# Depthwise convolution: PSUM placement of the two accumulation chains, and the emission timing of the tap line and the midway mean

A Trainium2 kernel in Tile, reviewed for correctness before it was run.

## The reference

~~~python
import math
import jax, jax.numpy as jnp
from jax import lax
import numpy as np
D_MODEL = 2048
BATCH = 1
SEQ = 256
DEPTH = 2
N_MIXERS = 2
ATT_GROUPS = ((128, 1), (512, 4), (2048, 16))
N_GROUPS = len(ATT_GROUPS)
HEAD_DIM = 128
HEADS_PER_GROUP = D_MODEL // HEAD_DIM
ATT_WIDTH = HEADS_PER_GROUP * HEAD_DIM
A_IN_COLS = 3 * N_GROUPS * ATT_WIDTH + ATT_WIDTH
BLOCK = 128
N_BUCKETS = 32
MAX_DISTANCE = 2048
CONV_WIDTH = 31
CONV_CH = D_MODEL
B_IN_COLS = 3 * CONV_CH
EPS = 1e-6
N_A = (DEPTH + 1) // 2
N_B = DEPTH // 2
kernel_name = "hybrid_dilated_attn_conformer_conv"
def _rmsnorm(x, g):
    xf = x.astype(jnp.float32)
    y = xf * lax.rsqrt(jnp.mean(xf * xf, axis=-1, keepdims=True) + EPS) * g.astype(jnp.float32)
    return y.astype(x.dtype)
def _head_rms(t, g):
    tf = t.astype(jnp.float32)
    return tf * lax.rsqrt(jnp.mean(tf * tf, axis=-1, keepdims=True) + EPS) * g.astype(jnp.float32)
def _t5_bucket(dist):
    max_exact = N_BUCKETS // 2
    is_small = dist < max_exact
    ratio = jnp.log(jnp.maximum(dist, 1).astype(jnp.float32) / max_exact) / math.log(MAX_DISTANCE / max_exact)
    large = max_exact + (ratio * (N_BUCKETS - max_exact)).astype(jnp.int32)
    large = jnp.minimum(large, N_BUCKETS - 1)
    return jnp.where(is_small, dist, large)
def _dilated_window_attention(q, k, v, bias_table, window, dilation):
    B, S, H, Dh = q.shape
    steps = window // dilation
    L = S // dilation
    Lp = -(-L // BLOCK) * BLOCK
    nb = Lp // BLOCK
    def gather(t):
        t = t.reshape(B, L, dilation, H, Dh).transpose(0, 2, 1, 3, 4).reshape(B * dilation, L, H, Dh)
        t = jnp.pad(t, ((0, 0), (0, Lp - L), (0, 0), (0, 0)))
        return t.reshape(B * dilation, nb, BLOCK, H, Dh)
    def with_prev(t):
        prev = jnp.pad(t[:, :-1], ((0, 0), (1, 0), (0, 0), (0, 0), (0, 0)))
        return jnp.concatenate([prev, t], axis=2)
    qb = gather(q)
    kk = with_prev(gather(k))
    vv = with_prev(gather(v))
    s = jnp.einsum('bnqhd,bnkhd->bnhqk', qb, kk) * (Dh ** -0.5)
    qi = jnp.arange(BLOCK)[:, None] + BLOCK
    kj = jnp.arange(2 * BLOCK)[None, :]
    step = qi - kj
    in_window = (step >= 0) & (step <= steps)
    bucket = _t5_bucket(jnp.maximum(step, 0) * dilation)
    bias = bias_table.astype(jnp.float32)[bucket].transpose(2, 0, 1)
    blk_ok = (jnp.arange(nb)[:, None, None] > 0) | (kj[None] >= BLOCK)
    mask = in_window[None] & blk_ok
    s = jnp.where(mask[None, :, None], s + bias[None, None], -jnp.inf)
    m = jnp.max(s, axis=-1, keepdims=True)
    p = jnp.exp(s - m)
    l = jnp.sum(p, axis=-1, keepdims=True)
    o = jnp.einsum('bnhqk,bnkhd->bnqhd', p / l, vv)
    lse = (m + jnp.log(l))[..., 0].transpose(0, 1, 3, 2)
    o = o.reshape(B * dilation, Lp, H, Dh)[:, :L]
    o = o.reshape(B, dilation, L, H, Dh).transpose(0, 2, 1, 3, 4).reshape(B, S, H, Dh)
    lse = lse.reshape(B * dilation, Lp, H)[:, :L]
    lse = lse.reshape(B, dilation, L, H).transpose(0, 2, 1, 3).reshape(B, S, H)
    return o, lse
def _mixer_a(h, w_in, q_gain, k_gain, w_out, rel_bias):
    B, S, _ = h.shape
    proj = h @ w_in
    qkv = proj[..., :3 * N_GROUPS * ATT_WIDTH].reshape(B, S, N_GROUPS, 3, HEADS_PER_GROUP, HEAD_DIM)
    z = proj[..., 3 * N_GROUPS * ATT_WIDTH:]
    outs, lses = [], []
    for g, (window, dilation) in enumerate(ATT_GROUPS):
        q = _head_rms(qkv[:, :, g, 0], q_gain[g])
        k = _head_rms(qkv[:, :, g, 1], k_gain[g])
        v = qkv[:, :, g, 2].astype(jnp.float32)
        table = rel_bias[:, g * HEADS_PER_GROUP:(g + 1) * HEADS_PER_GROUP]
        o, lse = _dilated_window_attention(q, k, v, table, window, dilation)
        outs.append(o)
        lses.append(lse)
    w = jax.nn.softmax(jnp.stack(lses, axis=0), axis=0)
    o = jnp.sum(w[..., None] * jnp.stack(outs, axis=0), axis=0)
    y = o.reshape(B, S, ATT_WIDTH) * jax.nn.silu(z.astype(jnp.float32))
    return y.astype(h.dtype) @ w_out
def _mixer_b(h, w_in, b_in, conv_w, conv_b, ln_g, ln_b, w_out, b_out):
    proj = h @ w_in + b_in
    a, ga, z = jnp.split(proj, 3, axis=-1)
    u = a * jax.nn.sigmoid(ga)
    u = lax.conv_general_dilated(
        u, conv_w[:, None, :].astype(u.dtype), window_strides=(1,),
        padding=((CONV_WIDTH - 1, 0),), dimension_numbers=('NWC', 'WIO', 'NWC'),
        feature_group_count=CONV_CH) + conv_b
    uf = u.astype(jnp.float32)
    mu = jnp.mean(uf, axis=-1, keepdims=True)
    var = jnp.mean(jnp.square(uf - mu), axis=-1, keepdims=True)
    uf = (uf - mu) * lax.rsqrt(var + EPS) * ln_g.astype(jnp.float32) + ln_b.astype(jnp.float32)
    y = jax.nn.silu(uf) * jax.nn.silu(z.astype(jnp.float32))
    return y.astype(h.dtype) @ w_out + b_out
def setup_inputs(seed: int = 0) -> dict:
    key = jax.random.key(seed)
    ks = jax.random.split(key, 16)
    f32 = jnp.float32
    nrm = lambda k, shape, scale: jax.random.normal(k, shape, f32) * scale
    return {
        "x": nrm(ks[0], (BATCH, SEQ, D_MODEL), 1.0),
        "norm_g": 1.0 + nrm(ks[1], (DEPTH, D_MODEL), 0.02),
        "rel_bias": nrm(ks[2], (N_BUCKETS, N_GROUPS * HEADS_PER_GROUP), 0.3),
        "a_w_in": nrm(ks[3], (N_A, D_MODEL, A_IN_COLS), D_MODEL ** -0.5),
        "a_q_gain": 1.0 + nrm(ks[4], (N_A, N_GROUPS, HEAD_DIM), 0.02),
        "a_k_gain": 1.0 + nrm(ks[5], (N_A, N_GROUPS, HEAD_DIM), 0.02),
        "a_w_out": nrm(ks[6], (N_A, ATT_WIDTH, D_MODEL), ATT_WIDTH ** -0.5),
        "b_w_in": nrm(ks[7], (N_B, D_MODEL, B_IN_COLS), D_MODEL ** -0.5),
        "b_b_in": nrm(ks[8], (N_B, B_IN_COLS), 0.02),
        "b_conv_w": nrm(ks[9], (N_B, CONV_WIDTH, CONV_CH), CONV_WIDTH ** -0.5),
        "b_conv_b": nrm(ks[10], (N_B, CONV_CH), 0.02),
        "b_ln_g": 1.0 + nrm(ks[11], (N_B, CONV_CH), 0.02),
        "b_ln_b": nrm(ks[12], (N_B, CONV_CH), 0.02),
        "b_w_out": nrm(ks[13], (N_B, CONV_CH, D_MODEL), CONV_CH ** -0.5),
        "b_b_out": nrm(ks[14], (N_B, D_MODEL), 0.02),
    }
def reference(x, norm_g, rel_bias, a_w_in, a_q_gain, a_k_gain, a_w_out,
              b_w_in, b_b_in, b_conv_w, b_conv_b, b_ln_g, b_ln_b, b_w_out, b_b_out):
    for i in range(DEPTH):
        h = _rmsnorm(x, norm_g[i])
        j = i // N_MIXERS
        if i % N_MIXERS == 0:
            x = x + _mixer_a(h, a_w_in[j], a_q_gain[j], a_k_gain[j], a_w_out[j], rel_bias)
        else:
            x = x + _mixer_b(h, b_w_in[j], b_b_in[j], b_conv_w[j], b_conv_b[j],
                             b_ln_g[j], b_ln_b[j], b_w_out[j], b_b_out[j])
    return x
_drawn_inputs = setup_inputs
def setup_inputs(seed=0):
    import zlib
    import numpy as np
    out = dict(_drawn_inputs(seed))
    spreads = {}
    factors = {'norm_g': 4.993,
     'a_q_gain': 8.0,
     'a_k_gain': 8.0,
     'b_b_in': 5.621,
     'b_conv_b': 11.226,
     'b_ln_g': 28.649,
     'b_ln_b': 28.76,
     'b_b_out': 23.864}
    for name, (base, spread) in spreads.items():
        noise = np.random.default_rng([zlib.crc32(name.encode()), seed]).standard_normal(out[name].shape)
        drawn = base * np.exp(spread * noise) if base else spread * noise
        out[name] = __import__('jax').numpy.asarray(drawn.astype(out[name].dtype))
    for name, factor in factors.items():
        out[name] = (out[name] * factor).astype(out[name].dtype)
    return out
~~~

## The kernel before

This version passed the check below.

~~~python
import math
from contextlib import ExitStack
import numpy as np
import concourse.bass as bass
import concourse.tile as tile
from concourse import mybir
from concourse.masks import make_identity
from concourse._compat import with_exitstack
F32 = mybir.dt.float32
F32R = mybir.dt.float32r
AF = mybir.ActivationFunctionType
ALU = mybir.AluOpType
AX = mybir.AxisListType
P = 128
D = 2048
S = 256
KT = D // P
NH = 16
NG = 3
DILATION = (1, 4, 16)
WINDOW = (128, 512, 2048)
NSET = 8
CG = 5
TAPS = 31
EPS = 1e-6
NEG = -1.0e30
N_BUCKETS = 32
MAX_DISTANCE = 2048
V_G0, V_G1, V_QG, V_KG, V_BIN = 0, 16, 32, 35, 38
V_CB, V_LG, V_LB, V_BO, V_CW = 86, 102, 118, 134, 150
V_N = V_CW + KT * TAPS
V_HEAD = V_BIN
@with_exitstack
def hybrid_kernel(ctx: ExitStack, tc: tile.TileContext, x_perm, x_tok, x_nat, vecs, rel, onehot, maskrow,
                  w_in, w_out, v_in, v_out, b_out, out):
    nc = tc.nc
    cpool = ctx.enter_context(tc.tile_pool(name="cpool", bufs=1))
    wpool = ctx.enter_context(tc.tile_pool(name="wpool", bufs=5))
    bpool = ctx.enter_context(tc.tile_pool(name="bpool", bufs=1))
    dram = ctx.enter_context(tc.tile_pool(name="dram", bufs=1, space=bass.MemoryType.DRAM))
    psum = ctx.enter_context(tc.tile_pool(name="psum", bufs=1, space=bass.MemoryType.PSUM))
    ctx.enter_context(tc.manual_schedule())
    def bank(tag, name, bufs):
        return psum.tile([P, 512], F32, tag=tag, name=name, bufs=bufs)
    turns = {"acc": 0, "t": 0}
    ring = [0, 1, 2, 3]
    def acc_tile(name):
        turns["acc"] += 1
        return bank(f"acc{ring[turns['acc'] % len(ring)]}", name, 1)
    def t_tile(name, i=None):
        if i is None:
            turns["t"] += 1
            i = turns["t"] % 2
        return bank(f"t{i}", name, 1)
    N_A = NSET * CG * 8
    N_WO = N_A + 2 * KT
    N_VI = N_WO + 6 * KT
    N_ALL = N_VI + 2 * KT
    LEAD = 3
    steps = {}
    def at(n, fn, *args):
        steps.setdefault(n, []).append((fn, args))
    NGLU = 8
    NB = 12
    def source(n):
        if n < N_A:
            return w_in[n]
        if n < N_WO:
            return w_out[n - N_A]
        if n < N_VI:
            return v_in[n - N_WO]
        return v_out[n - N_VI]
    def low_engine(n):
        if n < N_WO + 12:
            return nc.gpsimd if N_A + 3 <= n < N_A + 16 else nc.vector
        if n < N_VI - 3:
            return nc.gpsimd
        return nc.vector if n % 3 == 1 else nc.gpsimd
    staged = {}
    def new_chunk(n):
        raw = wpool.tile([P, 1024], F32, tag="raw", name=f"raw{n}")
        hi = wpool.tile([P, 1024], F32R, tag="hi", name=f"hi{n}")
        lo = wpool.tile([P, 1024], F32R, tag="lo", name=f"lo{n}")
        staged[n] = hi, lo
        return raw, hi, lo
    def stage(n):
        raw, hi, lo = new_chunk(n)
        if n < 8:
            xr = load_x(n)
        nc.sync.dma_start(raw, source(n))
        if n < LEAD:
            split_halves(n, raw, hi, lo, xr)
            return
        nc.scalar.copy(hi, raw)
        if n < 8:
            split_x(n, xr)
        low_engine(n).tensor_tensor(lo, raw, hi.bitcast(F32), op=ALU.subtract)
    def split_halves(n, raw, hi, lo, xr):
        for i in range(2):
            sl = slice(i * 512, (i + 1) * 512)
            nc.scalar.copy(hi[:, sl], raw[:, sl])
            x_split(2 * n + i, xr[:, i, :])
            nc.vector.tensor_tensor(lo[:, sl], raw[:, sl], hi[:, sl].bitcast(F32), op=ALU.subtract)
    vec = cpool.tile([P, V_N], F32, name="vec")
    ident = cpool.tile([P, P], F32, name="ident")
    ones = cpool.tile([P, 1], F32, name="ones")
    nhalf = cpool.tile([P, 4], F32, name="nhalf")
    nc.gpsimd.memset(ones, 1.0)
    nc.gpsimd.memset(nhalf, -0.5)
    def rsqrt_mean(dst, src, count, n):
        nc.gpsimd.tensor_scalar(dst, src, 1.0 / count, EPS, op0=ALU.mult, op1=ALU.add)
        nc.gpsimd.tensor_tensor(dst, dst, nhalf[:, :n], op=ALU.pow)
    xh = bpool.tile([P, KT, S], F32R, tag="xh", name="xh")
    xl = bpool.tile([P, KT, S], F32R, tag="xl", name="xl")
    mixed = {}
    def open_mixed():
        mixed["h"] = bpool.tile([P, NH, S], F32R, tag="yh", name="yh")
        mixed["l"] = bpool.tile([P, NH, S], F32R, tag="yl", name="yl")
    ph1 = ExitStack()
    apool = ph1.enter_context(tc.tile_pool(name="apool", bufs=1))
    r0 = cpool.tile([P, 2], F32, name="r0")
    r0h = cpool.tile([P, 2], F32, name="r0h")
    gqk = cpool.tile([P, NG], F32, name="gqk")
    ssx = cpool.tile([P, 2, 2], F32, name="ssx")
    def x_split(k, xr):
        g0 = vec[:, V_G0 + k:V_G0 + k + 1]
        if k == 0:
            nc.vector.tensor_scalar(xh[:, k, :], xr, g0, None, op0=ALU.mult)
        else:
            nc.scalar.activation(xh[:, k, :], xr, AF.Copy, scale=g0)
        nc.vector.scalar_tensor_tensor(xl[:, k, :], xr, g0, xh[:, k, :].bitcast(F32), op0=ALU.mult, op1=ALU.subtract)
    def load_first():
        xr = apool.tile([P, 2, S], F32, tag="sc", name="xr0", bufs=2)
        nc.gpsimd.dma_start(vec[:, :V_HEAD], vecs[:, :V_HEAD])
        raw, hi, lo = new_chunk(0)
        for i in range(2):
            sl = slice(i * 512, (i + 1) * 512)
            nc.sync.dma_start(raw[:, sl], source(0)[:, sl])
            nc.scalar.dma_start(xr[:, i:i + 1], x_perm[:, i:i + 1, :])
        warm_up()
        split_halves(0, raw, hi, lo, xr)
    def load_x(c):
        xr = apool.tile([P, 2, S], F32, tag=("sc", "pr")[c % 2], name=f"xr{c}", bufs=2)
        nc.sync.dma_start(xr, x_perm[:, c * 2:(c + 1) * 2, :])
        return xr
    def split_x(c, xr):
        for i in range(2):
            x_split(c * 2 + i, xr[:, i, :])
    def load_tokens(i):
        if i == 0:
            mixed["x"] = bpool.tile([P, 4, D // 2], F32, tag="yh", name="x_tok")
        nc.sync.dma_start(mixed["x"][:, i, :], x_tok[i])
    def token_squares(i):
        xt = mixed["x"][:, i, :]
        nc.scalar.activation(xt, xt, AF.Square, accum_out=ssx[:, i % 2, i // 2:i // 2 + 1])
    def warm_up():
        ps = t_tile("ps_warm")
        for i in range(20):
            nc.tensor.transpose(ps[:, (i % 4) * P:(i % 4 + 1) * P], ident, ident)
        e = cpool.tile([P, 4], F32, name="e_warm")
        nc.scalar.activation(e, nhalf, AF.Exp)
    def token_sums(ps, c0, src):
        for b in range(2):
            nc.tensor.matmul(ps[:, c0 + b:c0 + b + 1], lhsT=src[:, b * P:(b + 1) * P], rhs=ones, start=True, stop=True)
    for i in range(4):
        at(4 + i, load_tokens, i)
        at(7 + i, token_squares, i)
    def first_norm():
        mixed.clear()
        st = cpool.tile([P, 2], F32, name="st_r0")
        nc.vector.tensor_tensor(st, ssx[:, :, 0], ssx[:, :, 1], op=ALU.add)
        rsqrt_mean(r0, st, D, 2)
        nc.gpsimd.tensor_scalar(r0h, r0, 0.5, 0.0, op0=ALU.mult, op1=ALU.add)
        nc.vector.scalar_tensor_tensor(gqk, vec[:, V_QG:V_QG + NG], P ** -0.5, vec[:, V_KG:V_KG + NG],
                                       op0=ALU.mult, op1=ALU.mult)
        nc.sync.dma_start(vec[:, V_HEAD:], vecs[:, V_HEAD:])
    btab = dram.tile([NH, 4096], F32, name="btab")
    brow = {}
    def bias_load(part):
        if part == 0:
            brow["rb"] = apool.tile([N_BUCKETS, NG * NH], F32, name="rb")
            nc.sync.dma_start(brow["rb"], rel)
            brow["oh"] = bpool.tile([N_BUCKETS, 4096], F32, tag="yl", name="oh")
            nc.sync.dma_start(brow["oh"], onehot)
        else:
            brow["row"] = bpool.tile([NH, 4096], F32, tag="yh", name="row")
            nc.sync.dma_start(brow["row"], bass.AP(tensor=maskrow.tensor, offset=maskrow.offset, ap=[[0, NH], [1, 4096]]))
    def bias_split(f):
        if f == 0:
            brow["hi"] = apool.tile([N_BUCKETS, NG * NH], F32R, name="rb_hi")
            brow["lo"] = apool.tile([N_BUCKETS, NG * NH], F32R, name="rb_lo")
            nc.scalar.copy(brow["hi"], brow["rb"])
            nc.vector.tensor_tensor(brow["lo"], brow["rb"], brow["hi"].bitcast(F32), op=ALU.subtract)
        brow["oh_r"] = apool.tile([N_BUCKETS, 1024], F32R, tag="pp", name=f"oh_r{f}", bufs=1)
        nc.scalar.copy(brow["oh_r"], brow["oh"][:, f * 1024:(f + 1) * 1024])
    def bias_rows(f, half):
        ps = t_tile(f"ps_b{f}_{half}")
        for g, c0, c1 in (((0, 0, 512),), ((1, 0, 256), (2, 256, 512)))[half]:
            for i, part in enumerate(("hi", "lo")):
                nc.tensor.matmul(ps[:NH, c0:c1], lhsT=brow[part][:, g * NH:(g + 1) * NH],
                                 rhs=brow["oh_r"][:, half * 512 + c0:half * 512 + c1], start=i == 0, stop=i == 1)
        row = brow["row"][:, f * 1024 + half * 512:f * 1024 + (half + 1) * 512]
        nc.vector.tensor_tensor(row, ps[:NH, :], row, op=ALU.add)
    def bias_store(f):
        sl = slice(f * 1024, (f + 1) * 1024)
        nc.scalar.dma_start(btab[:, sl], brow["row"][:, sl])
    for i in range(2):
        at(11 + i, bias_load, i)
    for f, e in enumerate((17, 21, 23, 25)):
        at(e - 1, bias_split, f)
        at(e, bias_rows, f, 0)
        at(e + 1, bias_rows, f, 1)
        at(e + 2, bias_store, f)
    biases = {}
    def load_bias(head):
        bt = apool.tile([P, 2, 512], F32, tag="bt", name=f"bt{head}", bufs=2)
        base = btab[:, :]
        for f in range(4):
            src = bass.AP(tensor=base.tensor, offset=base.offset + head * 4096 + f * 1024,
                          ap=[[1, 64], [128, 8], [1, 64]])
            p0 = (f % 2) * 64
            nc.sync.dma_start(bt[p0:p0 + 64, f // 2, :].rearrange("p (s i) -> p s i", s=8), src)
        biases[head] = bt
    acc_a = {}
    def project(n):
        hi, lo = staged.pop(n)
        cg, kc = divmod(n, 8)
        if kc == 0:
            acc_a[cg] = [acc_tile(f"acc{cg}_{b}") for b in range(2)]
        acc = acc_a[cg]
        order = [(b, p) for b in range(2) for p in range(3)]
        if n < 8:
            order.sort(key=lambda x: x[1])
        for i in range(2):
            k = kc * 2 + i
            wh, wl = hi[:, i * 512:(i + 1) * 512], lo[:, i * 512:(i + 1) * 512]
            for b, p in order:
                sl = slice(b * P, (b + 1) * P)
                nc.tensor.matmul(acc[b], lhsT=(xl if p == 1 else xh)[:, k, sl], rhs=wl if p == 2 else wh,
                                 start=k == 0 and p == 0, stop=k == KT - 1 and p == 2)
    class Set:
        pass
    sets = [Set() for _ in range(NSET)]
    for hs in range(NSET):
        sets[hs].qk, sets[hs].qn, sets[hs].rq, sets[hs].pq, sets[hs].pp = {}, {}, {}, {}, {}
        sets[hs].pz, sets[hs].gz = {}, {}
        sets[hs].hs = hs
    def qk_sums(hs, g):
        acc = acc_a[hs * CG + g]
        for b in range(2):
            n = f"{hs}_{g}_{b}"
            sq = apool.tile([P, 4, P], F32, tag="sq", name=f"sq{n}", bufs=2)
            nc.scalar.activation(sq, acc[b].rearrange("p (c d) -> p c d", c=4), AF.Square, scale=r0[:, b:b + 1])
            ss = apool.tile([P, 4], F32, tag="ss", name=f"ss{n}", bufs=2)
            nc.vector.tensor_reduce(ss, sq, op=ALU.add, axis=AX.X)
            rq = apool.tile([P, 4], F32, tag="rq", name=f"rq{n}", bufs=2)
            rsqrt_mean(rq, ss, P, 4)
            nc.gpsimd.tensor_scalar(rq, rq, r0[:, b:b + 1], 0.0, op0=ALU.mult, op1=ALU.add)
            sets[hs].rq[g, b] = rq
    def qk_norm(hs, g):
        acc = acc_a.pop(hs * CG + g)
        for b in range(2):
            qn = apool.tile([P, 4, P], F32, tag="qn", name=f"qn{hs}_{g}_{b}", bufs=2)
            nc.vector.tensor_tensor(qn, acc[b].rearrange("p (c d) -> p c d", c=4),
                                    sets[hs].rq[g, b][:, :, None].to_broadcast([P, 4, P]), op=ALU.mult)
            sets[hs].qn[g, b] = qn
    def qk_turn(hs, g, b):
        ps = t_tile(f"psq{hs}_{g}_{b}").rearrange("p (c d) -> p c d", c=4)
        qn = sets[hs].qn.pop((g, b))
        for c in range(4):
            nc.tensor.transpose(ps[:, c, :], qn[:, c, :], ident)
        sets[hs].pq[g, b] = ps
    def qk_split(hs, g, b):
        if b == 0:
            sets[hs].qk[g] = apool.tile([P, 4, 2, S], F32R, tag="qk", name=f"qk{hs}_{g}", bufs=3)
        qk = sets[hs].qk[g]
        ps = sets[hs].pq.pop((g, b))
        sl = slice(b * P, (b + 1) * P)
        qh, ql, kh, kl = qk[:, 0:2, 0, sl], qk[:, 0:2, 1, sl], qk[:, 2:4, 0, sl], qk[:, 2:4, 1, sl]
        nc.scalar.copy(qh, ps[:, 0:2])
        nc.scalar.activation(kh, ps[:, 2:4], AF.Copy, scale=gqk[:, g:g + 1])
        nc.vector.tensor_tensor(ql, ps[:, 0:2], qh.bitcast(F32), op=ALU.subtract)
        nc.vector.scalar_tensor_tensor(kl, ps[:, 2:4], gqk[:, g:g + 1], kh.bitcast(F32), op0=ALU.mult, op1=ALU.subtract)
    def v_split(hs, part, width):
        acc = acc_a[hs * CG + 3 + part]
        out_ = []
        for b in range(2):
            vh = apool.tile([P, width], F32R, tag=f"vh{part}", name=f"vh{hs}_{part}_{b}", bufs=2)
            vl = apool.tile([P, width], F32R, tag=f"vl{part}", name=f"vl{hs}_{part}_{b}", bufs=2)
            nc.scalar.activation(vh, acc[b][:, :width], AF.Copy, scale=r0[:, b:b + 1])
            nc.vector.scalar_tensor_tensor(vl, acc[b][:, :width], r0[:, b:b + 1], vh.bitcast(F32),
                                           op0=ALU.mult, op1=ALU.subtract)
            out_.append((vh, vl))
        if part == 0:
            sets[hs].v01 = out_
        else:
            sets[hs].v2 = out_
    def z_take(hs):
        acc = acc_a.pop(hs * CG + 4)
        sets[hs].zs = []
        for b in range(2):
            zs = apool.tile([P, S], F32, tag="zs", name=f"zs{hs}_{b}", bufs=2)
            nc.scalar.activation(zs, acc[b][:, 256:512], AF.Copy, scale=r0h[:, b:b + 1])
            sets[hs].zs.append(zs)
    def z_gate(hs, b):
        zs = sets[hs].zs[b]
        e = apool.tile([P, S], F32, tag="e", name=f"e{hs}_{b}", bufs=2)
        nc.scalar.activation(e, zs, AF.Tanh)
        nc.vector.scalar_tensor_tensor(zs, e, 1.0, zs, op0=ALU.add, op1=ALU.mult)
    class Unit:
        pass
    def scores(u):
        sl = slice(u.b * P, (u.b + 1) * P)
        u.ps = bank("s", f"s{u.n}", 1)
        u.py = t_tile(f"sy{u.n}").rearrange("p (g c k) -> p g c k", g=2, c=2)
        q, k = u.set.qk[0][:, u.h], u.set.qk[0][:, 2 + u.h]
        for n, (i, j) in enumerate(((0, 0), (0, 1), (1, 0))):
            nc.tensor.matmul(u.ps[:, :S], lhsT=q[:, i, sl], rhs=k[:, j, :], start=n == 0, stop=n == 2)
        for g in range(2):
            q, k = u.set.qk[1 + g][:, u.h], u.set.qk[1 + g][:, 2 + u.h]
            nc.tensor.matmul(u.py[:, g], lhsT=q[:, 0, sl], rhs=k[:, :, sl], start=True, stop=False, skip_group_check=True)
            nc.tensor.matmul(u.py[:, g, 0, :], lhsT=q[:, 1, sl], rhs=k[:, 0, sl], start=False, stop=True,
                             skip_group_check=True)
    def softmax(u):
        sc = apool.tile([P, 512], F32, tag="sc", name=f"sc{u.n}", bufs=2)
        u.m = apool.tile([P, 4], F32, tag="m", name=f"m{u.n}", bufs=4)
        bias = biases[u.head][:, u.b, :].rearrange("p (s i) -> p s i", s=8)[:, :, ::-1]
        s8 = sc.rearrange("p (s i) -> p s i", s=8)
        s4 = sc[:, S:].rearrange("p (g k) -> p g k", g=2)
        nc.vector.tensor_tensor(s8[:, 0:4], u.ps[:, :S].rearrange("p (s i) -> p s i", s=4), bias[:, 0:4], op=ALU.add)
        nc.vector.tensor_tensor(s8[:, 4:8].rearrange("p (g s) i -> p g s i", g=2),
                                u.py[:, :, 0, :].rearrange("p g (s i) -> p g s i", s=2),
                                bias[:, 4:8].rearrange("p (g s) i -> p g s i", g=2), op=ALU.add)
        nc.vector.tensor_tensor(s4, s4, u.py[:, :, 1, :], op=ALU.add)
        nc.vector.tensor_reduce(u.m[:, 1:2], sc, op=ALU.max, axis=AX.X, negate=True)
        u.pr = apool.tile([P, 4, P], F32, tag="pr", name=f"pr{u.n}", bufs=2)
        nc.scalar.activation(u.pr.rearrange("p a b -> p (a b)"), sc, AF.Exp, bias=u.m[:, 1:2], accum_out=u.m[:, 2:3])
    def weigh(u):
        nc.vector.reciprocal(u.m[:, 3:4], u.m[:, 2:3])
        zs = u.set.zs[u.b][:, u.h * P:(u.h + 1) * P]
        nc.vector.tensor_scalar(zs, zs, u.m[:, 3:4], None, op0=ALU.mult)
    def turn(u):
        u.pt = t_tile(f"pt{u.n}").rearrange("p (c q) -> p c q", c=4)
        for c in range(4):
            nc.tensor.transpose(u.pt[:, c, :], u.pr[:, c, :], ident)
    def split(u):
        if u.b == 0:
            u.set.pp[u.h] = apool.tile([P, 4, 4, P], F32R, tag="pp", name=f"pp{u.n}", bufs=1)
        pp = u.set.pp[u.h]
        hi, lo = pp[:, :, 1 + u.b, :], pp[:, :, 3 * u.b, :]
        nc.scalar.copy(hi, u.pt)
        nc.vector.tensor_tensor(lo, u.pt, hi.bitcast(F32), op=ALU.subtract)
    def values(st, h):
        pp, v01, v2 = st.pp.pop(h), st.v01, st.v2
        st.po = bank("o", f"o{st.hs}_{h}", 1)
        po = st.po
        cs = slice(h * P, (h + 1) * P)
        for i in range(2):
            vh, vl = v01[i]
            nc.tensor.matmul(po, lhsT=vh[:, cs], rhs=pp[:, i, :, :], start=i == 0, stop=False, skip_group_check=True)
            nc.tensor.matmul(po[:, P:3 * P], lhsT=vl[:, cs], rhs=pp[:, i, 1:3, :], start=False, stop=False,
                             skip_group_check=True)
        for b in range(2):
            q0 = (1 + b) * P
            for i, ((vh, vl), col) in enumerate(((v01[b], 2 + h), (v2[b], h))):
                cs = slice(col * P, (col + 1) * P)
                nc.tensor.matmul(po[:, 2 * b * P:2 * (b + 1) * P], lhsT=vh[:, cs], rhs=pp[:, 2 + i, 2 * b:2 * b + 2, :],
                                 start=False, stop=False, skip_group_check=True)
                nc.tensor.matmul(po[:, q0:q0 + P], lhsT=vl[:, cs], rhs=pp[:, 2 + i, 1 + b, :],
                                 start=False, stop=i == 1, skip_group_check=True)
    def gated(st, h):
        po = st.po.rearrange("p (c q) -> p c q", c=4)
        xs = apool.tile([P, 2, P], F32, tag="xs", name=f"xs{st.hs}_{h}", bufs=1)
        st.y = apool.tile([P, 2, P], F32, tag="y", name=f"y{st.hs}_{h}", bufs=2)
        nc.scalar.copy(xs, po[:, 0:4:3, :])
        nc.vector.tensor_tensor(st.y, po[:, 1:3, :], xs, op=ALU.add)
        nc.vector.tensor_tensor(st.y, st.y, st.gz.pop(h), op=ALU.mult)
    def y_split(st, h):
        head = 2 * st.hs + h
        src = st.y.rearrange("p b (f i) -> p (b f) i", f=2)
        if not mixed:
            open_mixed()
        hi = mixed["h"][:, head, :].rearrange("p (i f) -> p f i", f=4)
        lo = mixed["l"][:, head, :].rearrange("p (i f) -> p f i", f=4)
        nc.scalar.copy(hi, src)
        nc.vector.tensor_tensor(lo, src, hi.bitcast(F32), op=ALU.subtract)
    def z_turn(st, h):
        st.pz[h] = t_tile(f"pz{st.hs}_{h}")
        for b in range(2):
            nc.tensor.transpose(st.pz[h][:, b * P:(b + 1) * P], st.zs[b][:, h * P:(h + 1) * P], ident)
    def z_put(st, h):
        st.gz[h] = apool.tile([P, 2, P], F32, tag="gz", name=f"gz{st.hs}_{h}", bufs=2)
        nc.scalar.copy(st.gz[h].rearrange("p b q -> p (b q)"), st.pz.pop(h)[:, :2 * P])
    for hs in range(NSET):
        n0 = hs * CG * 8
        last = hs == NSET - 1
        for h in range(2):
            at(n0 + 34 + 2 * h, load_bias, 2 * hs + h)
        for g in range(NG):
            e = n0 + g * 8 + 7
            if e == 7:
                at(e + 4, first_norm)
                e += 4
            at(e + 1, qk_sums, hs, g)
            at(e + 3, qk_norm, hs, g)
            late = 2 * (hs > 0 and g == 0)
            at(e + late + 4, qk_turn, hs, g, 0)
            at(e + late + 5, qk_split, hs, g, 0)
            at(e + 3 * late // 2 + 5, qk_turn, hs, g, 1)
            at(e + 3 * late // 2 + 6, qk_split, hs, g, 1)
        at(n0 + 32, v_split, hs, 0, 512)
        e = n0 + 39
        at(e + 1 - last, v_split, hs, 1, 256)
        at(e + 1 - last, z_take, hs)
        at(e + 2 + last, z_gate, hs, 0)
        at(e + 3 + 2 * last, z_gate, hs, 1)
        for i in range(4):
            u = Unit()
            u.set, u.h, u.b, u.head, u.n = sets[hs], i // 2, i % 2, 2 * hs + i // 2, f"{hs}_{i}"
            t = e + 1 + 2 * i if last else e + 3 + 3 * i
            for dt, fn in ((0, scores), (1, softmax), (2, weigh), (3, turn), (4, split)):
                at(t + dt, fn, u)
            if u.b == 1:
                at(t + 5, values, sets[hs], u.h)
                if last and u.h == 0:
                    t += 2
                at(t + 4, z_turn, sets[hs], u.h)
                at(t + 5, z_put, sets[hs], u.h)
                at(t + 6 - (last and u.h == 0), gated, sets[hs], u.h)
                at(t + 7 - (last and u.h == 0), y_split, sets[hs], u.h)
    oacc = {}
    def three(acc, xh_, xl_, wh, wl, first, last):
        nc.tensor.matmul(acc, lhsT=xh_, rhs=wh, start=first, stop=False)
        nc.tensor.matmul(acc, lhsT=xl_, rhs=wh, start=False, stop=False)
        nc.tensor.matmul(acc, lhsT=xh_, rhs=wl, start=False, stop=last)
    def pair(accs, hi, lo, kc, mh, ml, blocks_first):
        order = [(i, b) for i in range(2) for b in range(2)]
        if blocks_first:
            order.sort(key=lambda x: x[1])
        for i, b in order:
            k, cs, ts = 2 * kc + i, slice(i * 512, (i + 1) * 512), slice(b * P, (b + 1) * P)
            three(accs[b], mh[:, k, ts], ml[:, k, ts], hi[:, cs], lo[:, cs], k == 0, k == KT - 1)
    def project_out(n, n0, mh, ml, tag):
        hi, lo = staged.pop(n)
        m = n - n0
        if m < KT:
            if m == 0:
                for cg in range(2):
                    oacc[cg] = [acc_tile(f"{tag}{cg}_{b}") for b in range(2)]
            for cg in range(2):
                cs = slice(cg * 512, (cg + 1) * 512)
                for b in range(2):
                    ts = slice(b * P, (b + 1) * P)
                    three(oacc[cg][b], mh[:, m, ts], ml[:, m, ts], hi[:, cs], lo[:, cs], m == 0, m == KT - 1)
            return
        cg, kc = divmod(m, 8)
        if kc == 0:
            oacc[cg] = [acc_tile(f"{tag}{cg}_{b}") for b in range(2)]
        pair(oacc[cg], hi, lo, kc, mh, ml, kc == 7)
    f = Set()
    def load_residual():
        f.x1 = bpool.tile([P, 2, D], F32, tag="xh", name="x1")
        for q in range(4):
            sl = slice(q * 512, (q + 1) * 512)
            at(N_A + 1 + 2 * q, nc.sync.dma_start, f.x1[:, :, sl], x_nat[:, :, sl])
    def open_second():
        ph1.close()
        f.pool = ctx.enter_context(tc.tile_pool(name="fpool", bufs=1))
        f.hh = f.pool.tile([P, KT, S], F32R, name="hh")
        f.hl = f.pool.tile([P, KT, S], F32R, name="hl")
        f.bo = f.pool.tile([P, 2 * D], F32, tag="gate", name="bo")
        f.d = bpool.tile([P, KT, S], F32, tag="xl", name="d")
        f.ss1 = f.pool.tile([P, 2, 4], F32, name="ss1")
        f.mu = f.pool.tile([P, S], F32, name="mu")
        f.sb = f.pool.tile([P, 512], F32, name="sb")
    def residual(cg):
        for b in range(2):
            xs = f.x1[:, b, cg * 512:(cg + 1) * 512]
            nc.vector.tensor_tensor(xs, oacc[cg][b], xs, op=ALU.add)
        oacc.pop(cg)
    def square_sum(cg):
        for b in range(2):
            sq = f.pool.tile([P, 512], F32, tag="ev", name=f"sq1_{cg}_{b}", bufs=4)
            nc.scalar.activation(sq, f.x1[:, b, cg * 512:(cg + 1) * 512], AF.Square, accum_out=f.ss1[:, b, cg:cg + 1])
    def x_turn(q):
        f.pt[q] = t_tile(f"px{q}").rearrange("p (c t) -> p c t", c=2)
        for c in range(2):
            for b in range(2):
                ct = 2 * q + c
                nc.tensor.transpose(f.pt[q][:, c, b * P:(b + 1) * P], f.x1[:, b, ct * P:(ct + 1) * P], ident)
    def h_split(q):
        ps = f.pt.pop(q)
        for c in range(2):
            ct = 2 * q + c
            g1 = vec[:, V_G1 + ct:V_G1 + ct + 1]
            nc.scalar.activation(f.hh[:, ct, :], ps[:, c], AF.Copy, scale=g1)
            nc.vector.scalar_tensor_tensor(f.hl[:, ct, :], ps[:, c], g1, f.hh[:, ct, :].bitcast(F32),
                                           op0=ALU.mult, op1=ALU.subtract)
    f.pt = {}
    at(N_A, load_residual)
    at(N_A + 14, open_second)
    for cg, e in enumerate((N_A + 15, N_A + 15, N_A + 23, N_A + 31)):
        at(e, residual, cg)
        e += 2 * (cg == 1)
        at(e + 1, square_sum, cg)
        for i in range(2):
            at(e + 1 + i, x_turn, 2 * cg + i)
            at(e + 2 + i, h_split, 2 * cg + i)
    def spread(ps, c0, col):
        for b in range(2):
            nc.tensor.matmul(ps[:, c0 + b * P:c0 + (b + 1) * P], lhsT=col[:, b:b + 1].to_broadcast([P, P]), rhs=ident,
                             start=True, stop=True)
    def r1_sums():
        st = f.pool.tile([P, 2], F32, name="st_r1")
        nc.vector.tensor_reduce(st, f.ss1, op=ALU.add, axis=AX.X)
        f.r1 = f.pool.tile([P, 2], F32, name="r1")
        rsqrt_mean(f.r1, st, D, 2)
    def bias_fetch():
        nc.sync.dma_start(f.bo[:, :D], bass.AP(tensor=b_out.tensor, offset=b_out.offset, ap=[[0, P], [1, D]]))
    def bias_add(b):
        nc.vector.tensor_tensor(f.x1[:, b, :], f.x1[:, b, :], f.bo[:, :D], op=ALU.add)
        if b == 1:
            f.gate = f.pool.tile([P, KT, S], F32, tag="gate", name="gate")
    at(N_WO + 1, r1_sums)
    at(N_WO - 4, bias_fetch)
    at(N_WO + 4, bias_add, 0)
    at(N_WO + 6, bias_add, 1)
    acc_b, ev_b, ps_g = {}, {}, {}
    def project_b(n):
        hi, lo = staged.pop(n)
        g, kc = divmod(n - N_WO, 8)
        if kc == 0:
            if g == 0:
                ring[:] = [i for i in ring if i != 3]
                open_convolution()
            acc_b[g] = [acc_tile(f"b{g}_{b}") for b in range(2)]
        pair(acc_b[g], hi, lo, kc, f.hh, f.hl, kc in (0, 7))
    def open_convolution():
        f.sums = bank("acc3", "sums", 1)
        f.u = []
        for i in range(2):
            u = bpool.tile([P, 8, TAPS - 1 + S], F32, tag=("yh", "yl")[i], name=f"u{i}")
            nc.gpsimd.memset(u[:, :, :TAPS - 1], 0.0)
            f.u += [u[:, j, :] for j in range(8)]
    def take_group(g):
        accs = acc_b.pop(g)
        ev_b[g] = []
        for b in range(2):
            ev = f.pool.tile([P, 512], F32, tag="ev", name=f"ev{g}_{b}", bufs=4)
            nc.scalar.activation(ev, accs[b], AF.Copy, scale=f.r1[:, b:b + 1])
            ev_b[g].append(ev)
    def turn_group(g, part, t):
        ps = ps_g[g, part] = t_tile(f"pg{g}_{part}", t).rearrange("p (c t) -> p c t", c=2)
        for c in range(2):
            for b in range(2):
                ct = 2 * part + c
                nc.tensor.transpose(ps[:, c, b * P:(b + 1) * P], ev_b[g][b][:, ct * P:(ct + 1) * P], ident)
    line = []
    HALF_J = 6
    CHUNK = 2.72
    clock = [0.0]
    def busy(us):
        clock[0] += us
    def run_line(now):
        clock[0] = max(clock[0], now)
        while line and clock[0] < now + CHUNK:
            cost, fn, args = line.pop(0)[1:]
            fn(*args)
            busy(cost)
    def glu(g):
        pa, pg = ps_g.pop((g, 0)), ps_g.pop((g, 1))
        ev_b.pop(g)
        for c in range(2):
            j = 2 * g + c
            tg = f.pool.tile([P, S], F32, tag="tg", name=f"tg{j}", bufs=2)
            nc.scalar.activation(tg, pg[:, c], AF.Sigmoid, bias=vec[:, V_BIN + 16 + j:V_BIN + 17 + j])
            nc.vector.scalar_tensor_tensor(f.u[j][:, TAPS - 1:], pa[:, c], vec[:, V_BIN + j:V_BIN + j + 1], tg,
                                           op0=ALU.add, op1=ALU.mult)
            busy(0.4)
            at(f.n + 1, conv_line, j, f.u[j])
    def conv_line(j, u):
        c = []
        cw = V_CW + j * TAPS
        before = [i for i, x in enumerate(line) if x[0] == ("merge", j - 2)]
        first = (("first", j), 0.0, conv_first, (j, u, cw, c))
        if before:
            line.insert(before[0] + 1, first)
        else:
            conv_first(j, u, cw, c)
        for t in range(2, TAPS):
            line.append((("tap", j), 0.4, conv_tap, (u, cw, c, t)))
        line.append((("merge", j), 0.7, conv_merge, (j, c)))
    def conv_first(j, u, cw, c):
        ps = bank(("s", "o")[j % 2], f"c{j}", 1)
        c += [ps[:, :S], ps[:, S:]]
        nc.scalar.activation(c[0], u[:, 0:S], AF.Identity, scale=vec[:, cw:cw + 1], bias=vec[:, V_CB + j:V_CB + j + 1])
        nc.scalar.activation(c[1], u[:, 1:1 + S], AF.Copy, scale=vec[:, cw + 1:cw + 2])
    def conv_tap(u, cw, c, t):
        nc.vector.scalar_tensor_tensor(c[t % 2], u[:, t:t + S], vec[:, cw + t:cw + t + 1], c[t % 2],
                                       op0=ALU.mult, op1=ALU.add)
    def conv_merge(j, c):
        half = f.pool.tile([P, S], F32, tag="half", name=f"half{j}", bufs=2)
        if j <= HALF_J:
            nc.scalar.copy(half, c[1])
        else:
            nc.vector.tensor_tensor(half, c[1], f.mu, op=ALU.subtract)
        nc.vector.tensor_tensor(f.d[:, j, :], c[0], half, op=ALU.add)
        if j == 0:
            nc.scalar.copy(f.sums[:, S:], f.d[:, 0, :])
        elif j < HALF_J:
            nc.vector.tensor_tensor(f.sums[:, S:], f.sums[:, S:], f.d[:, j, :], op=ALU.add)
            busy(0.36)
            if j == HALF_J - 1:
                nc.scalar.copy(f.sb[:, :S], f.sums[:, S:])
                at(f.n + 1, mid_sums)
                at(f.n + 2, mid_spread)
        elif j == HALF_J:
            nc.vector.tensor_tensor(f.d[:, :j + 1, :], f.d[:, :j + 1, :], f.mu[:, None, :].to_broadcast([P, j + 1, S]),
                                    op=ALU.subtract)
            busy(2.2)
            for i in (0, j, *range(1, j)):
                squares(i)
        else:
            squares(j)
    def mid_sums():
        token_sums(f.sums, 0, f.sb[:, :S])
        f.mc = f.pool.tile([P, 2], F32, name="mc")
        nc.vector.tensor_scalar(f.mc, f.sums[:, :2], 1.0 / (HALF_J * P), None, op0=ALU.mult)
    def mid_spread():
        spread(f.sums, 0, f.mc)
        nc.scalar.copy(f.mu, f.sums[:, :S])
    def squares(j):
        d = f.d[:, j, :]
        if j == 0:
            nc.scalar.activation(f.sums[:, :S], d, AF.Square)
            return
        sq = f.pool.tile([P, S], F32, tag="sq1", name=f"lsq{j}", bufs=2)
        nc.scalar.activation(sq, d, AF.Square)
        if j == HALF_J:
            nc.scalar.copy(f.sums[:, S:], d)
        before = [i for i, x in enumerate(line) if x[0][0] == "sum"]
        place = before[-1] + 2 if before else 3
        line.insert(min(place, len(line)), (("sum", j), 0.75 if j > HALF_J else 0.4, gather, (j, sq)))
    def gather(j, sq):
        out_ = f.sb if j == KT - 1 else f.sums
        if j > HALF_J:
            nc.vector.tensor_tensor(out_[:, S:], f.sums[:, S:], f.d[:, j, :], op=ALU.add)
        nc.vector.tensor_tensor(out_[:, :S], f.sums[:, :S], sq, op=ALU.add)
        if j == KT - 1:
            ring[:] = [0, 1, 2, 3]
            at(f.n + 1, ln_sums)
    def ln_sums():
        f.ps = t_tile("ps_ln", 0)
        token_sums(f.ps, 0, f.sb[:, S:])
        token_sums(f.ps, 2, f.sb[:, :S])
        st = f.pool.tile([P, 4], F32, name="st_ln")
        nc.vector.tensor_scalar(st, f.ps[:, :4], 1.0 / D, None, op0=ALU.mult)
        vv = f.pool.tile([P, 2], F32, name="vv")
        nc.vector.tensor_tensor(vv, st[:, :2], st[:, :2], op=ALU.mult)
        nc.vector.tensor_tensor(vv, st[:, 2:4], vv, op=ALU.subtract)
        f.rn = f.pool.tile([P, 4], F32, name="rn")
        rsqrt_mean(f.rn[:, :2], vv, 1, 2)
        nc.vector.scalar_tensor_tensor(f.rn[:, 2:4], st[:, :2], -1.0, f.rn[:, :2], op0=ALU.mult, op1=ALU.mult)
        at(f.n + 1, ln_spread)
    def ln_spread():
        f.rnb = t_tile("ps_rn", 0).rearrange("p (a b) -> p a b", a=2)
        spread(f.rnb[:, 0, :], 0, f.rn[:, 0:2])
        spread(f.rnb[:, 1, :], 0, f.rn[:, 2:4])
        f.bh = bpool.tile([P, KT, S], F32R, tag="yh", name="bh")
        f.bl = bpool.tile([P, KT, S], F32R, tag="yl", name="bl")
        f.nq = {}
        for q in range(KT // 2):
            t = max(f.n + 1 + 3 * q // 2, N_VI + 2 * q - 6)
            for dt, fn in ((0, norm), (0, norm_silu), (1, norm_gate), (1, norm_high), (2, norm_low)):
                at(t + dt, fn, q)
    def norm(q):
        js = slice(2 * q, 2 * q + 2)
        uq = f.nq[q] = bank(("s", "o")[q % 2], f"nq{q}", 1).rearrange("p (a b) -> p a b", a=2)
        for i in range(2):
            nc.vector.tensor_tensor((f.d[:, js, :], uq)[i], f.d[:, js, :], f.rnb[:, i:i + 1, :].to_broadcast([P, 2, S]),
                                    op=(ALU.mult, ALU.add)[i])
    def norm_silu(q):
        for i in range(2):
            j = 2 * q + i
            nc.scalar.activation(f.nq[q][:, i, :], f.nq[q][:, i, :], AF.Silu, scale=vec[:, V_LG + j:V_LG + j + 1],
                                 bias=vec[:, V_LB + j:V_LB + j + 1])
    def norm_gate(q):
        js = slice(2 * q, 2 * q + 2)
        nc.vector.tensor_tensor(f.nq[q], f.nq[q], f.gate[:, js, :], op=ALU.mult)
    def norm_high(q):
        js = slice(2 * q, 2 * q + 2)
        nc.scalar.copy(f.bh[:, js, :], f.nq[q])
    def norm_low(q):
        js = slice(2 * q, 2 * q + 2)
        nc.vector.tensor_tensor(f.bl[:, js, :], f.nq.pop(q), f.bh[:, js, :].bitcast(F32), op=ALU.subtract)
    def z_silu(g, part):
        ps = ps_g.pop((g, part))
        for c in range(2):
            j = 4 * (g - NGLU) + 2 * part + c
            nc.scalar.activation(f.gate[:, j, :], ps[:, c], AF.Silu, bias=vec[:, V_BIN + 32 + j:V_BIN + 33 + j])
    for g in range(NB):
        e = N_WO + 8 * g + 7
        at(e, take_group, g)
        if g < NGLU:
            at(e + 1, turn_group, g, 1, 1)
            at(e + 1, turn_group, g, 0, 0)
            at(e + 2, glu, g)
        else:
            for part in range(2):
                at(e + 1 + 2 * part, turn_group, g, part, 1)
                at(e + 2 + 2 * part, z_silu, g, part)
    def store(cg):
        accs = oacc.pop(cg)
        for b in range(2):
            o = f.pool.tile([P, 512], F32, tag="ev", name=f"ob{cg}_{b}", bufs=4)
            for h in range(1 + (cg == 3 and b == 1)):
                sl = slice(h * S, (h + 1) * S) if cg == 3 and b == 1 else slice(0, 512)
                c0 = cg * 512
                nc.vector.tensor_tensor(o[:, sl], accs[b][:, sl], f.x1[:, b, c0 + sl.start:c0 + sl.stop], op=ALU.add)
                (nc.sync, nc.scalar)[h].dma_start(out[b * P:(b + 1) * P, c0 + sl.start:c0 + sl.stop], o[:, sl])
    for cg, m in enumerate((15, 15, 23, 31)):
        at(N_VI + m, store, cg)
    make_identity(nc, ident)
    load_first()
    for n in range(1, LEAD):
        stage(n)
    for n in range(N_ALL):
        f.n = n
        if n + LEAD < N_ALL:
            stage(n + LEAD)
        if n < N_A:
            project(n)
        elif n < N_WO:
            project_out(n, N_A, mixed["h"], mixed["l"], "wo")
        elif n < N_VI:
            project_b(n)
        else:
            project_out(n, N_VI, f.bh, f.bl, "vo")
        for fn, args in steps.pop(n, ()):
            fn(*args)
        if N_WO <= n:
            run_line(CHUNK * (n - N_WO))
def _bucket(dist):
    half = N_BUCKETS // 2
    d = np.maximum(dist, 1).astype(np.float32)
    ratio = np.log(d / np.float32(half)).astype(np.float32) / np.float32(math.log(MAX_DISTANCE / half))
    large = half + (ratio * np.float32(N_BUCKETS - half)).astype(np.int32)
    return np.where(dist < half, dist, np.minimum(large, N_BUCKETS - 1))
def _bias_constants():
    onehot = np.zeros((N_BUCKETS, 4, 8, 128), np.float32)
    mask = np.full((4, 8, 128), NEG, np.float32)
    for f in range(4):
        for s in range(8):
            g = 0 if s < 4 else 1 if s < 6 else 2
            fk = s if s < 4 else 2 * (f // 2) + s % 2
            dil, win = DILATION[g], WINDOW[g]
            for j in range(127):
                dist = 4 * (j - 63) + f - fk
                if dist >= 0 and dist % dil == 0 and dist <= win:
                    mask[f, s, j] = 0.0
                    onehot[int(_bucket(np.array(dist))), f, s, j] = 1.0
    return onehot.reshape(N_BUCKETS, 4096), mask.reshape(1, 4096)
def _groups(w):
    c = w.shape[1]
    return w.reshape(8, 2, P, c, 512).transpose(3, 0, 2, 1, 4).reshape(c * 8, P, 1024)
def _out_chunks(w):
    return np.concatenate([w[:, :1024].reshape(KT, P, 1024), _groups(w[:, 1024:].reshape(D, 2, 512))])
def kernel(**inputs):
    import concourse.bacc as _bacc
    import concourse.tile as _tile
    from concourse.bass_utils import run_bass_kernel_spmd as _run
    a = {k: np.asarray(v) for k, v in inputs.items()}
    x = a["x"][0]
    arrays = {}
    arrays["x_perm"] = x.reshape(64, 4, KT, P).transpose(3, 2, 1, 0).reshape(P, KT, S)
    arrays["x_tok"] = x.reshape(64, 4, D).transpose(1, 0, 2).reshape(2, P, 2, D // 2).transpose(2, 0, 1, 3).reshape(4, P, D // 2)
    arrays["x_nat"] = x.reshape(2, P, D).transpose(1, 0, 2)
    def cols(v):
        return v.reshape(-1, P).T
    arrays["vecs"] = np.concatenate([
        cols(a["norm_g"][0]), cols(a["norm_g"][1]), a["a_q_gain"][0].T, a["a_k_gain"][0].T,
        cols(a["b_b_in"][0]), cols(a["b_conv_b"][0]), cols(a["b_ln_g"][0]), cols(a["b_ln_b"][0]),
        cols(a["b_b_out"][0]),
        a["b_conv_w"][0].reshape(TAPS, KT, P).transpose(2, 1, 0).reshape(P, KT * TAPS)], axis=1)
    arrays["rel"] = a["rel_bias"]
    arrays["onehot"], arrays["maskrow"] = _bias_constants()
    w = a["a_w_in"][0].reshape(D, 10, NSET, 2 * P)
    order = [0, 1, 3, 4, 6, 7, 2, 5, 8, 9]
    w = np.stack([w[:, o] for o in order], axis=2)
    w = w.reshape(8, 2, P, NSET, CG, 512).transpose(3, 4, 0, 2, 1, 5)
    arrays["w_in"] = w.reshape(NSET * CG * 8, P, 1024)
    arrays["w_out"] = _out_chunks(a["a_w_out"][0])
    vi = a["b_w_in"][0].reshape(D, 3, 8, 2 * P)
    ag = vi[:, :2].transpose(0, 2, 1, 3).reshape(D, 8, 512)
    arrays["v_in"] = _groups(np.concatenate([ag, vi[:, 2].reshape(D, 4, 512)], axis=1))
    arrays["v_out"] = _out_chunks(a["b_w_out"][0])
    arrays["b_out"] = a["b_b_out"]
    arrays = {k: np.ascontiguousarray(v) for k, v in arrays.items()}
    nc = _bacc.Bacc("TRN2", target_bir_lowering=False, num_devices=1)
    args = [nc.dram_tensor(k, v.shape, mybir.dt.from_np(v.dtype), kind="ExternalInput").ap() for k, v in arrays.items()]
    args.append(nc.dram_tensor("out_t", (S, D), F32, kind="ExternalOutput").ap())
    with _tile.TileContext(nc) as tc:
        hybrid_kernel(tc, *args)
    r = _run(nc, [arrays], core_ids=[0])
    got = np.asarray(r.results[0]["out_t"])
    return got[None]
~~~

## The change

The depthwise convolution sums its even and odd taps in two chains per channel. The change gives each chain its own PSUM bank, held for the whole convolution, with successive channels alternating between the banks' two halves. Consecutive taps then touch different banks and need not wait for each other. The cost model of the tap line is adjusted to 0.41, and the midway mean is issued a few chunks later so that TensorE does not wait for it.

~~~diff
--- before.py
+++ after.py
@@ -536,8 +536,9 @@
             acc_b[g] = [acc_tile(f"b{g}_{b}") for b in range(2)]
         pair(acc_b[g], hi, lo, kc, f.hh, f.hl, kc in (0, 7))
     def open_convolution():
         f.sums = bank("acc3", "sums", 1)
+        f.chains = [bank("s", "c0", 1), bank("o", "c1", 1)]
         f.u = []
         for i in range(2):
             u = bpool.tile([P, 8, TAPS - 1 + S], F32, tag=("yh", "yl")[i], name=f"u{i}")
             nc.gpsimd.memset(u[:, :, :TAPS - 1], 0.0)
@@ -587,13 +588,12 @@
             line.insert(before[0] + 1, first)
         else:
             conv_first(j, u, cw, c)
         for t in range(2, TAPS):
-            line.append((("tap", j), 0.4, conv_tap, (u, cw, c, t)))
+            line.append((("tap", j), 0.41, conv_tap, (u, cw, c, t)))
         line.append((("merge", j), 0.7, conv_merge, (j, c)))
     def conv_first(j, u, cw, c):
-        ps = bank(("s", "o")[j % 2], f"c{j}", 1)
-        c += [ps[:, :S], ps[:, S:]]
+        c += [ps[:, j % 2 * S:(j % 2 + 1) * S] for ps in f.chains]
         nc.scalar.activation(c[0], u[:, 0:S], AF.Identity, scale=vec[:, cw:cw + 1], bias=vec[:, V_CB + j:V_CB + j + 1])
         nc.scalar.activation(c[1], u[:, 1:1 + S], AF.Copy, scale=vec[:, cw + 1:cw + 2])
     def conv_tap(u, cw, c, t):
         nc.vector.scalar_tensor_tensor(c[t % 2], u[:, t:t + S], vec[:, cw + t:cw + t + 1], c[t % 2],
@@ -611,10 +611,10 @@
             nc.vector.tensor_tensor(f.sums[:, S:], f.sums[:, S:], f.d[:, j, :], op=ALU.add)
             busy(0.36)
             if j == HALF_J - 1:
                 nc.scalar.copy(f.sb[:, :S], f.sums[:, S:])
-                at(f.n + 1, mid_sums)
-                at(f.n + 2, mid_spread)
+                at(f.n + 2, mid_sums)
+                at(f.n + 4, mid_spread)
         elif j == HALF_J:
             nc.vector.tensor_tensor(f.d[:, :j + 1, :], f.d[:, :j + 1, :], f.mu[:, None, :].to_broadcast([P, j + 1, S]),
                                     op=ALU.subtract)
             busy(2.2)
~~~

## The check

The check is the build for the chip, then a run in the instruction-level simulator with its race detector on. The run must end, and the outputs must be finite and agree with the reference within bounds. The ways it can end:

A. it passes
B. a data race: two accesses to the same memory (SBUF, PSUM or DRAM) that nothing orders, a PSUM bank conflict among them
C. a semaphore race: a wait that different increments can meet, or an increment or clear that is not ordered with a wait and can change what the wait sees
D. deadlock or hang: instructions wait on each other for ever, whether the build finds the cycle, the simulator stops, or the run times out
E. NaN or inf turns up in an output or on the way
F. wrong values: finite, but they differ from the reference by more than the check allows
G. a read of memory that was never written or still holds another tile's data, or an access out of bounds
H. the build refuses the kernel: no space, an operand or instruction that the hardware rules do not allow, or a check of the builder such as low-precision accumulation
I. the chip stops the program with an error

## The review, before the run

**Shapes and slots (safe).** `ps[:, j % 2 * S:(j % 2 + 1) * S]` gives columns 0–255 or 256–511 of a 512-column bank. Both halves are fully written by `conv_first` before any tap reads them. The earlier "s" and "o" tiles end near step 333, and `open_convolution` runs at 352. The next "s"/"o" tiles are `nq{q}`, written only after `gather(15)`, hence after every access to `f.chains`. No tap takes two PSUM inputs. The arithmetic and its order are unchanged.

**Reuse of a half (safe).** Channel j takes the half of j-2. `conv_line` puts `conv_first(j)` directly after `merge(j-2)`, or emits it at once if that merge is already out.

**Midway mean (safe).** Steps are counted from `N_WO`.
- Merge 5 is emitted at clock 105.88, which is step 38. `mid_sums` follows at 40 and `mid_spread` at 42.
- Merge 6, the first reader of `f.mu`, comes at 119.63, which is step 43. Nothing touches `f.sums` or `f.sb` in between.

**End of the line (safe, tight).**
- From 27.2, the work before `gather(15)` is 190.24 (taps) + 11.2 + 1.8 + 2.2 + 2.4 + 6.0 + 5.6 = 219.44. The clock is then 246.64, below 91 × 2.72 = 247.52, so it runs at step 90.
- `ln_spread` runs at 92 and `norm_low(0)` at 95. `project_out` reads `f.bh` and `f.bl` at 96.
- The ring regains acc3 before the four output accumulators are allocated.

**Bank sharing between ScalarE and VectorE (least trusted).** Channel j-1's taps and `conv_first(j)` used to be in different banks. Now both lie in the same two banks, in different halves. The page "PSUM — Partial Sum Buffer" of the Trainium skill says that two engines on one bank and quadrant collide even at disjoint columns. Tile therefore serialises two engines' accesses to one bank of a tensor. Every tap of channel j-1 emitted after `conv_first(j)` must wait for it on ScalarE.

This matters at merge 6, whose code runs `for i in (0, j, *range(1, j)): squares(i)`.
- `squares(0)` needs no `sq`. The others take `lsq6, lsq1, lsq2, lsq3, lsq4, lsq5` from `tag="sq1"` with `bufs=2`.
- ScalarE can write `lsq6` and `lsq1`. `lsq2` needs the slot of `lsq6`, whose only reader is `gather(6)`. That gather is still in `line`, so it is emitted later.

Before the change this forward wait resolved, because VectorE could reach `gather(6)` without further ScalarE work.

Line contents after merge 6: `conv_line(8)` ran at step 42 while merge 6 was still queued, so `first 8` sits directly behind it. With no sum queued, `place` is 3, giving `[first 8, tap7 t=2, tap7 t=3, sum 6, tap7 t=4, sum 1, …]`.

The queues then read:
- ScalarE: `lsq6`, copy, `lsq1`, `lsq2` (waits for `gather(6)`), `lsq3`–`lsq5`, `conv_first(8)`.
- VectorE: subtraction of `f.mu`, tap7 t=2, tap7 t=3, `gather(6)`.

Tap7 t=2 writes `f.chains[0][:, 256:]`, while `conv_first(8)` writes `f.chains[0][:, :256]` earlier in program order. The tap therefore waits for `conv_first(8)`, which stands behind `lsq2` on ScalarE. `lsq2` waits for `gather(6)`, which stands behind the tap on VectorE. That closes a cycle.

In the old code channel 7 accumulated in bank "o" and channel 8 started in bank "s", so this edge did not exist.

The cycle needs each engine to keep its written order, which `tc.manual_schedule()` suggests. If the scheduler may move `conv_first(8)` ahead of the blocked squares, or `gather(6)` ahead of the taps, the kernel passes. No wait found outside merge 6 points forward in program order: from merge 7 on, each `lsq` slot was freed by a gather already emitted.

**Races.** Same-bank ScalarE and VectorE writes already occurred in the old kernel, in `conv_first`'s second half against tap 2, and passed.

Chances: A 0.28, B 0.04, C 0.01, D 0.62, E 0.01, F 0.01, G 0.02, H 0.01, I 0.00.

Forecast: D

## The result

The version deadlocked.

~~~text
DeadlockException: Deadlock detected!
Tile raw404_10601 (needed by I-10604, InstDMACopy from kernel.py::90) is waiting for a slot of tag 'raw' of pool 'wpool' (bufs=5); all of that tag's slots are held by raw399_10466, raw400_10484, raw401_10511, raw402_10536, raw403_10564.
Tile lsq2_10458 (needed by I-10459, InstActivation from kernel.py::638) is waiting for a slot of tag 'sq1' of pool 'fpool' (bufs=2); all of that tag's slots are held by lsq1_10456, lsq6_10453.
If the tiles on a line above must be live at the same time, raise bufs= for their tag or give some of them another tag.
  line 802, in kernel: with _tile.TileContext(nc) as tc:
~~~

## The repair

A later version passed the same check. Against the failing version:

~~~diff
--- before.py
+++ after.py
@@ -634,7 +634,7 @@
         if j == 0:
             nc.scalar.activation(f.sums[:, :S], d, AF.Square)
             return
-        sq = f.pool.tile([P, S], F32, tag="sq1", name=f"lsq{j}", bufs=2)
+        sq = f.pool.tile([P, S], F32, tag="sq1", name=f"lsq{j}", bufs=8)
         nc.scalar.activation(sq, d, AF.Square)
         if j == HALF_J:
             nc.scalar.copy(f.sums[:, S:], d)
~~~

## Why

**The fault.** Two things meet.

- **The old forward wait.** Merge 6 runs `for i in (0, j, *range(1, j)): squares(i)`. `squares(0)` takes no tile. The other six take one each from `tag="sq1"` with `bufs=2`. The first two slots go to lsq6 and lsq1. The Activation for lsq2 is the waiter, and it stands earlier in the code than `gather(6)`, the reader that would free lsq6. `gather(6)` is only placed in `line` and is emitted later. The old kernel had this wait too and passed.
- **The new coupling.** `c += [ps[:, j % 2 * S:(j % 2 + 1) * S] for ps in f.chains]` puts channels 7 and 8 in opposite halves of the same two banks. The builder orders accesses to one bank of a tensor even when their columns differ. Before, channel 7 used bank "o" and channel 8 used bank "s".

**Order of events.** `conv_line(8)` runs at step 42 (counted from `N_WO`), while merge 6 is still queued. So `first 8` is inserted directly behind merge 6, and `place` is 3 for the first sum. The line becomes `[first 8, tap7 t=2, tap7 t=3, sum 6, tap7 t=4, sum 1, …]`.

1. ScalarE stops at lsq2, which waits for `gather(6)`.
2. `conv_first(8)` stands behind lsq2 on ScalarE.
3. Channel 7's tap t=2 follows `conv_first(8)` in the code and shares bank `f.chains[0]` with it, so VectorE waits there.
4. `gather(6)` stands behind that tap on VectorE. The cycle is closed.

**The numbers agree.** lsq6_10453, lsq1_10456 and lsq2_10458 leave room for three more tile-and-instruction pairs, up to 10465. raw399_10466 follows at once.

A plain trip issues 18 numbers: three tiles, a DMA, a copy, a subtraction and 12 matmuls. From raw399 to raw400 the gap is exactly 18, so the line emits nothing at step 44. The 2.9 charged for merge 6 took the clock to 122.53, past that step's limit of 122.40.

From raw400 to raw401 the gap is 27. The nine extra fit step 45: two instructions of `conv_first(8)`, four taps and the gathers of 6, 1 and 2.

**The raw line of the message** is a consequence. Chunk 399 is staged one trip after merge 6, so its `nc.scalar.copy(hi, raw)` and those of 400 to 403 are behind lsq2 on ScalarE. Those five hold all `raw` slots, and raw404 waits.

**The repair.** Its only change is `bufs=2` to `bufs=8` for `sq1`. lsq6 and lsq1 to lsq5 need six slots at once, so none waits for a gather emitted later. ScalarE reaches `conv_first(8)`, the tap runs, and `gather(6)` follows. lsq7 and lsq8 fit too. Later ones reuse slots whose gathers are already emitted. This is a cure: it removes the wait that pointed forward in the code. The bank coupling stays, as plain serialisation.

By this count six slots would suffice and five would not, because lsq5 would still wait for `gather(6)` (not run). Six added slots cost 6 KiB per partition.

The change to 0.41 and the later `mid_sums` and `mid_spread` are unchanged by the repair. Both of those are emitted before merge 6.

**Not settled.** The message names slots only. The edge from `conv_first(8)` to the tap is inferred from the code, from the builder's bank rule and from the old version passing. No run isolates it.

## On a chip

As built, nothing reaches a chip, because the builder stops. The same waits issued by hand would hang it: the Trainium skill's page "PSUM — Partial Sum Buffer" calls the ScalarE and VectorE queues strict FIFO, so neither queue could pass its blocked head; this rests on that page and the code, and was not run.

## The review in hindsight

The review named the fault and its letter. The deciding step was to follow the same-bank rule into the one place with an existing forward wait: "`lsq2` needs the slot of `lsq6`, whose only reader is `gather(6)`. That gather is still in `line`, so it is emitted later." It then worked out the line after merge 6 and found the tap between `conv_first(8)` and `gather(6)`. The tool named lsq2 as the waiter on `sq1`, with lsq1 and lsq6 as holders, and the numbering fits the order it gave.

One small gap: its ScalarE queue puts `conv_first(8)` directly after `lsq3`–`lsq5`. The clock it computed for merge 6, plus 0.7 and 2.2, delays the line to step 45, so the copies of raw399 and raw400 come between. Those copies and the ones after them explain the `raw` line of the message. The cycle is unaffected. It rightly kept open whether the engines hold their written order. That chunks 399 to 403 still hold their slots fits ScalarE keeping it.

## What to carry to other kernels

When buffers move so that two independent streams share a PSUM bank, list the new engine-to-engine waits this creates, disjoint columns included. Then look for tiles that wait for a slot whose releasing reader is emitted later in the code. With each engine in its written order, such a wait passes only while the engine with the reader can get there without any work queued behind the blocked instruction, and one new edge can close the cycle. For a burst of tiles of one tag, count how many are written before the first release is emitted, and give the tag at least that many slots.
